# A change to a kernel

A Trainium2 kernel in Tile. Each change is traced through the code before it is run; then its result is given, and at the end why.

## The inputs

From the reference program:

~~~python
D_MODEL = 1024
BATCH = 1
SEQ = 256
DEPTH = 2
POOL_WINDOWS = (2, 4, 8, 16)
N_POOL_GROUPS = len(POOL_WINDOWS)
POOL_WIDTH = D_MODEL // 2
POOL_GROUP = POOL_WIDTH // N_POOL_GROUPS
RET_HEADS = 4
RET_QK_DIM = 64
RET_V_DIM = 128
RET_WIDTH = RET_HEADS * RET_V_DIM
RET_CHUNK = 128
ROPE_BASE = 10000.0
AB_SPLITS = (POOL_WIDTH,
             POOL_WIDTH + RET_HEADS * RET_QK_DIM,
             POOL_WIDTH + 2 * RET_HEADS * RET_QK_DIM,
             POOL_WIDTH + 2 * RET_HEADS * RET_QK_DIM + RET_WIDTH)
AB_IN = POOL_WIDTH + 2 * RET_HEADS * RET_QK_DIM + 2 * RET_WIDTH
AB_OUT_IN = POOL_WIDTH + RET_WIDTH
HGRN_HEADS = 8
HGRN_EXPAND = 128
HGRN_FDIM = HGRN_HEADS * HGRN_EXPAND
HGRN_V_DIM = D_MODEL // HGRN_HEADS
HGRN_CHUNK = 32
C_SPLITS = (HGRN_FDIM, 2 * HGRN_FDIM, 2 * HGRN_FDIM + D_MODEL)
C_IN = 2 * HGRN_FDIM + 2 * D_MODEL
PEER_HEADS = 8
PEER_NKEYS = 128
PEER_EXPERTS = PEER_NKEYS * PEER_NKEYS
PEER_KEY_DIM = 256
PEER_HALF = PEER_KEY_DIM // 2
def setup_inputs(seed=0):
    out = dict(first_inputs(seed))
    for name, value in second_inputs(seed + 1).items():
        if name != "x":
            out[name + "_2"] = value
    return out
def setup_inputs(seed=0):
    import zlib
    import numpy as np
    out = dict(_drawn_inputs(seed))
    spreads = {}
    factors = {'pool_scale': 3.306, 'ret_norm_g': 3.698, 'hgrn_norm_g': 4.118}
    for name, (base, spread) in spreads.items():
        noise = np.random.default_rng([zlib.crc32(name.encode()), seed]).standard_normal(out[name].shape)
        drawn = base * np.exp(spread * noise) if base else spread * noise
        out[name] = jnp.asarray(drawn.astype(out[name].dtype))
    for name, factor in factors.items():
        out[name] = (out[name] * factor).astype(out[name].dtype)
    return out
~~~

## The kernel

This version passes the check below. Parts that the changes do not touch are left out, as marked.

~~~python
import math
from contextlib import ExitStack, nullcontext
import numpy as np
import concourse.bass as bass
import concourse.tile as tile
from concourse import mybir
from concourse.masks import make_identity
from concourse._compat import with_exitstack
F32 = mybir.dt.float32
F32R = mybir.dt.float32r
F16 = mybir.dt.float16
U32 = mybir.dt.uint32
AF = mybir.ActivationFunctionType
ALU = mybir.AluOpType
AX = mybir.AxisListType.X
P = 128
T = 256
NT = 2
D = 1024
KT = D // P
META = 16
L = META + T
NCHUNK = 64
HEADS = 8
TOPK = 16
ALPHA = 4 ** 0.25
LN_EPS = 1e-5
EPS = 1e-6
LOWEST = -3.0e38
TG = 8
GSCALE = 1024.0
URGENT = 400
POOL_EVERY = 3
TAIL = 4
NEXT = 1
BG_TOP = 1250
BG_GATE = 1250
HALVES = slice(0, 512), slice(512, 1024)
class Kern:
    def __init__(self, ctx, tc, a):
        self.tc, self.nc, self.a = tc, tc.nc, a
        pool = lambda name, bufs, **kw: ctx.enter_context(tc.tile_pool(name=name, bufs=bufs, **kw))
# ... lines 43 to 54 left out
        self.ident = self.const.tile([P, P], F32, name="ident")
        make_identity(nc, self.ident)
        self.eps_ln = self.const.tile([P, 1], F32, name="eps_ln")
        nc.vector.memset(self.eps_ln, LN_EPS)
        self.eps_rms = self.const.tile([P, 1], F32, name="eps_rms")
        nc.vector.memset(self.eps_rms, EPS)
    def tables(self):
        nc = self.nc
        self.iota_h = self.const.tile([P, P], F16, name="iota_h")
        self.iota16 = self.const.tile([P, TOPK], F32, name="iota16")
        nc.gpsimd.dma_start(out=self.iota16, in_=self.a["c_iota"][0:TOPK].partition_broadcast(P))
        ior = self.ring.tile([P, T], F32, tag="ch", name="ior", bufs=4)[:, :P]
        nc.gpsimd.dma_start(out=ior, in_=self.a["c_iota"].partition_broadcast(P))
        nc.gpsimd.tensor_copy(self.iota_h, ior)
    def mm(self):
        return self.pmm.tile([P, 512], F32, tag="mm", name="mm")
    def acc(self):
        return [self.pacc.tile([P, 512], F32, tag="acc", name="acc") for _ in range(2)]
    def slot(self):
        return Carve(self.slots.tile([P, 8192], F32, tag="slot", name="slot"))
    def xsplit_tiles(self):
        xh = self.xt.tile([P, KT, L], F32R, tag="xh", name="xh")
        xl = self.xt.tile([P, KT, L], F32R, tag="xl", name="xl")
        return xh, xl
    def tick(self):
        for g in list(self.queue):
            if next(g, self) is self:
                self.queue.remove(g)
    def drain(self):
        while self.queue:
            self.tick()
    def paced(self, work, budget):
        credit = 0.0
        while True:
            credit += budget
            with self.tc.issue_after(self.last.ins):
                while credit > 0:
                    c = next(work, self)
                    if c is self:
                        return
                    if not c:
# ... lines 96 to 99 left out
    def behind(self, ins):
        return self.tc.issue_after(ins.ins) if ins is not None else nullcontext()
    def later(self, work):
        while True:
            with self.behind(self.last), self.behind(self.last_hi), self.behind(self.last_load):
                if next(work, self) is self:
                    return
            yield
    def split(self, hi, lo, src, scale=None):
        nc = self.nc
        if scale is None:
            self.last_copy = nc.scalar.copy(hi, src)
            return nc.vector.tensor_sub(lo, src, hi)
        else:
            nc.scalar.activation(hi, src, AF.Copy, scale=scale)
            return nc.vector.scalar_tensor_tensor(lo, src, scale, hi.bitcast(F32), op0=ALU.mult, op1=ALU.subtract)
    def feed(self, plan):
        self.pool_every = 0
        def pieces():
            n = 0
            for dram, ends in plan:
                for c in range(dram.shape[0]):
                    r = self.ring.tile([P, 1024], F32, tag="raw", name="raw", bufs=4)
# ... lines 123 to 127 left out
                    else:
                        hi = self.ring.tile([P, 1024], F32R, tag="hi", name="hi", bufs=3)
                        lo = self.ring.tile([P, 1024], F32R, tag="lo", name="lo", bufs=3)
                    self.last_load = self.nc.sync.dma_start(out=r, in_=dram[c])
                    n += 1
                    if self.pool_every and n % self.pool_every == 0:
                        self.nc.scalar.copy(hi, r)
                        self.nc.gpsimd.tensor_sub(lo, r, hi)
                    else:
                        self.last = self.split(hi, lo, r)
                        self.last_hi = self.last_copy
                    yield hi, lo
        self.pieces = pieces()
        self.ahead = []
    def look(self, n, after=None):
        with ExitStack() as st:
            if after is not None:
                st.enter_context(self.tc.issue_after(after.ins))
            while len(self.ahead) < n:
                self.ahead.append(next(self.pieces, None))
    def wsplit(self, k=None):
        self.look(3)
        t = self.ahead.pop(0)
        return t if k is None else tuple(x.rearrange("p (k n) -> p k n", k=k) for x in t)
    def to_dmajor(self, xh, xl, src, off, rows, scale_cols=None):
        nc = self.nc
        n = src.shape[-1] // P
        per = min(512 // rows, n)
        last = None
        for k0 in range(0, n, per):
            ps = self.mm()
            m = min(per, n - k0)
            for i in range(m):
                k = k0 + i
                nc.tensor.transpose(ps[:, i * rows:(i + 1) * rows], src[:, k * P:(k + 1) * P],
                                    self.ident[:rows, :rows])
            if scale_cols is None:
                v = ps[:, :m * rows].rearrange("p (k t) -> p k t", k=m)
                last = self.split(xh[:, k0:k0 + m, off:off + rows], xl[:, k0:k0 + m, off:off + rows], v)
            else:
                for i in range(m):
                    k = k0 + i
                    last = self.split(xh[:, k, off:off + rows], xl[:, k, off:off + rows],
                                      ps[:, i * rows:(i + 1) * rows], scale=scale_cols[:, k:k + 1])
        return last
    def mm3(self, out, lhs, rhs, first, last):
        (ah, al), (bh, bl) = lhs, rhs
        nc = self.nc
        nc.tensor.matmul(out, ah, bh, start=first, stop=False)
        nc.tensor.matmul(out, ah, bl, start=False, stop=False)
        return nc.tensor.matmul(out, al, bh, start=False, stop=last)
    def bcast_row(self, out, dram_row):
        self.nc.sync.dma_start(out=out, in_=dram_row.partition_broadcast(P))
    def rstd(self, out, var, eps, scale=1.0):
        nc = self.nc
        self.last_sqrt = nc.scalar.activation(out, var, AF.Sqrt, bias=eps[:out.shape[0]], scale=scale)
        nc.vector.reciprocal(out, out)
    def preload_sqrt(self):
        t = self.small.tile([P, 1], F32, name="warm")
        self.tc.keep_in_program_order(self.nc.scalar.activation(t, self.eps_ln, AF.Sqrt))
    def moments(self, src, rows=P):
        nc = self.nc
        st = self.small.tile([P, 2, 6], F32, name="st")
        for i in range(2):
            nc.vector.bn_stats(out=st[:rows, i], in_=src[:, i * 512:(i + 1) * 512])
        mv = self.small.tile([P, 2], F32, name="mv")
        nc.vector.bn_aggr(out=mv[:rows], in_=st[:rows].rearrange("p a b -> p (a b)"))
        return mv
    def scale_rows(self, y, src, tb, scale, row, op):
        nc = self.nc
        if tb:
            return nc.vector.scalar_tensor_tensor(y, src, scale, row, op0=ALU.mult, op1=op)
        nc.scalar.mul(y, src, scale)
        return nc.gpsimd.tensor_tensor(y, y, row, op=op)
    def turn(self, x, n, after):
        for tb in range(NT):
            with self.behind(after), self.behind(self.last_sqrt), self.behind(self.last_mm):
                for i, e in enumerate(HALVES):
                    last = self.to_dmajor(x[0][:, 4 * i:], x[1][:, 4 * i:], n[:, tb, e], META + tb * P, P)
        self.look(3, last)
        return last
    def layer_norm(self, h, pre, gb, x, then=None, n=None):
        nc = self.nc
        st = [self.small.tile([P, 2, 6], F32, name="st") for _ in range(NT)]
        def add(tb, i):
            hv = h[:, tb, HALVES[i]]
            nc.vector.scalar_tensor_tensor(hv, hv, ALPHA, pre[tb][i], op0=ALU.mult, op1=ALU.add)
            return nc.vector.bn_stats(out=st[tb][:, i], in_=hv)
        def scale(tb):
            mv = self.small.tile([P, 2], F32, name="mv")
            rs = self.small.tile([P, 1], F32, name="rs")
            nc.vector.bn_aggr(out=mv, in_=st[tb].rearrange("p a b -> p (a b)"))
            self.last_sqrt = nc.scalar.activation(rs, mv[:, 1:2], AF.Sqrt, bias=self.eps_ln)
            last = None
            for i, e in enumerate(HALVES):
                hv = h[:, tb, e]
                with self.behind(last if tb else None):
                    nc.vector.scalar_tensor_tensor(hv, hv, mv[:, 0:1], gb[:, 0, e], op0=ALU.subtract, op1=ALU.mult)
                if i == 0:
                    nc.vector.reciprocal(rs, rs)
                last = self.scale_rows(hv, hv, tb, rs, gb[:, 1, e], ALU.add)
            return last
        with self.tc.high_priority(URGENT):
            for i in range(2):
                add(0, i)
            scale(0)
            for i in range(2):
                first = add(1, i)
            if then:
                with self.behind(first):
                    then(0)
            last = scale(1)
            if then:
                last = then(1)
            return self.turn(x, h if n is None else n, last)
    def rms_norm(self, h, row, n, tb):
        nc = self.nc
        ss = self.small.tile([P, 2], F32, name="ss2")
        for i, e in enumerate(HALVES):
            nc.scalar.activation(n[:, tb, e], h[:, tb, e], AF.Square, accum_out=ss[:, i:i + 1])
        rs = self.small.tile([P, 1], F32, name="rs")
        nc.vector.tensor_add(rs, ss[:, 0:1], ss[:, 1:2])
        self.rstd(rs, rs, self.eps_rms, scale=1.0 / D)
        for e in HALVES:
            last = self.scale_rows(n[:, tb, e], h[:, tb, e], tb, rs, row[:, e], ALU.mult)
        return last
    def rms_scale(self, src, rows=P):
        nc = self.nc
        mv = self.moments(src, rows)
        rs = self.small.tile([P, 1], F32, name="rs")
        nc.vector.scalar_tensor_tensor(rs[:rows], mv[:rows, 0:1], mv[:rows, 0:1], mv[:rows, 1:2],
                                       op0=ALU.mult, op1=ALU.add)
        self.rstd(rs[:rows], rs[:rows], self.eps_rms)
        return rs
    def load_rows(self, w, *rows):
        t = w.take([len(rows), D])
        for i, r in enumerate(rows):
            self.bcast_row(t[:, i], r)
        return t
    def spill(self, h):
        d = self.dram.tile([P, NT, D], F32, tag="h", name="hd")
        self.nc.gpsimd.dma_start(out=d, in_=h)
        return d
    def reload(self, w, d):
        h = w.take([NT, D])
        self.nc.gpsimd.dma_start(out=h, in_=d)
        return h
    def opening(self, groups):
        n = [len(g[1]) for g in groups]
        at = [0] * len(groups)
        for part in range(3):
            for i, (out, terms) in enumerate(groups):
                for a, b, p in terms:
                    if p == part:
                        self.nc.tensor.matmul(out, a, b, start=at[i] == 0, stop=at[i] == n[i] - 1)
                        at[i] += 1
    def first_tok(self, xh, xl):
        ps = [self.mm()[:, :256] for _ in range(NT)]
        ws = [self.wsplit(4) for _ in range(2)]
        groups = []
        for tb in range(NT):
            t = slice(META + tb * P, META + (tb + 1) * P)
            terms = []
            for k in range(KT):
# ... lines 292 to 297 left out
        return ps
    def first_dm(self, xh, xl, off):
        groups = []
        for _ in range(2):
            hi, lo = self.wsplit(KT)
            terms = []
            for k in range(KT):
                terms += [(hi[:, k], xh[:, k, off:], 0), (hi[:, k], xl[:, k, off:], 1), (lo[:, k], xh[:, k, off:], 2)]
            groups.append((self.mm()[:, :L - off], terms))
        self.opening(groups)
        self.tick()
        self.tick()
        return [g[0] for g in groups]
    def proj_tok(self, xh, xl):
        ps = [self.mm()[:, :256] for _ in range(NT)]
        for kk in range(0, KT, 4):
            hi, lo = self.wsplit(4)
            for tb in range(NT):
                t = slice(META + tb * P, META + (tb + 1) * P)
                for i in range(4):
                    k = kk + i
                    self.mm3(ps[tb], (xh[:, k, t], xl[:, k, t]), (hi[:, i], lo[:, i]), k == 0, k == KT - 1)
            self.tick()
        return ps
    def proj_dm(self, xh, xl, off):
        hi, lo = self.wsplit(KT)
        ps = self.mm()[:, :L - off]
        for k in range(KT):
            self.mm3(ps, (hi[:, k], lo[:, k]), (xh[:, k, off:], xl[:, k, off:]), k == 0, k == KT - 1)
        self.tick()
        return ps
    def out_rows(self, n, y, accs, after=lambda k: None):
        def row(yk, w, tb, m, k):
            t, e = slice(tb * P, (tb + 1) * P), slice(m * 512, (m + 1) * 512)
            return self.mm3(accs[tb][m], (yk[0][:, t], yk[1][:, t]), (w[0][:, e], w[1][:, e]), k == 0, k == n - 1)
        nxt = y(0)
        for k in range(n - TAIL):
            cur, nxt = nxt, y(k + 1)
            w = self.wsplit()
            for tb in range(NT):
                for m in range(2):
                    row(cur, w, tb, m, k)
            self.tick()
            after(k)
        ys = [nxt] + [y(k) for k in range(n - TAIL + 1, n)]
        self.look(TAIL + NEXT)
        ws = [self.ahead.pop(0) for _ in range(TAIL)]
        for tb in range(NT):
            for m in range(2):
                for i in range(TAIL):
                    self.last_mm = row(ys[i], ws[i], tb, m, n - TAIL + i)
    def peer(self, xh, xl, keys, late):
        nc = self.nc
# ... lines 351 to 359 left out
        S = sc.take([HEADS, NT, 2, P])
        V = sc.take([NT, HEADS, 2, TOPK])
        I = sc.take([NT, HEADS, 2, TOPK]).bitcast(U32)
# ... lines 363 to 366 left out
        trs = self.res.tile([P, 4, T, 2], F16, tag="trs", name="trs")
        def top16(vals, idx, src, wk):
            n = 340 if src.shape[-1] > P else 210
            nc.vector.max(out=vals[:, 0:8], in_=src)
            yield n
            nc.vector.max_index(out=idx[:, 0:8], in_max=vals[:, 0:8], in_values=src)
            yield n
            nc.vector.match_replace(out=wk, in_to_replace=vals[:, 0:8], in_values=src, imm_value=LOWEST)
            yield n
            nc.vector.max(out=vals[:, 8:16], in_=wk)
            yield n
            nc.vector.max_index(out=idx[:, 8:16], in_max=vals[:, 8:16], in_values=wk)
            yield n
        def abreast(gens):
            while gens:
                for g in list(gens):
                    c = next(g, self)
                    if c is self:
                        gens.remove(g)
                    else:
                        yield c
        def retrieve(h):
            yield from abreast([top16(V[:, tb, h, p], I[:, tb, h, p], S[:, h, tb, p], work[:, tb, p])
                                for tb in range(NT) for p in range(2)])
            for tb in range(NT):
                nc.vector.tensor_add(cand[:, tb], V[:, tb, h, 0].unsqueeze(2).to_broadcast([P, TOPK, TOPK]),
                                     V[:, tb, h, 1].unsqueeze(1).to_broadcast([P, TOPK, TOPK]))
                yield 340
            yield from abreast([top16(best[:, tb, h], pos[:, tb, h], cand[:, tb].rearrange("p a b -> p (a b)"),
                                      work[:, tb].rearrange("p a b -> p (a b)")) for tb in range(NT)])
        def finish(tb):
            f, kt, eqt, itt = dec[:, tb], ku[:, tb], eq[:, tb], it[:, tb]
            g = f[:, 2].rearrange("p (h k) -> p h k", h=HEADS)
            sm = self.small.tile([P, HEADS, 1], F32, tag="sm", name="sm")
# ... lines 401 to 440 left out
        def retrieval():
            for h in range(HEADS):
                while len(ready) <= h:
                    yield 0
                yield from retrieve(h)
            yield from abreast([finish(0), finish(1)])
        def similar(h, q):
            qs = qsb[h % 2]
            for i in range(2):
                nc.scalar.copy(qs[:, i], q[i])
            yield
            s = self.mm().rearrange("p (t i n) -> p t i n", t=NT, i=2)
            for tb in range(NT):
                for p in range(2):
                    nc.tensor.matmul(s[:, tb, p], qs[:, p, tb * P:(tb + 1) * P], keysT[:, h, p], start=True, stop=True)
            nc.scalar.copy(S[:, h], s)
            ready.append(h)
        def product():
            ps = self.mm().rearrange("p (i t) -> p i t", i=2)
            for i in range(2):
                hi, lo = self.wsplit(KT)
                for k in range(KT):
                    self.mm3(ps[:, i], (hi[:, k], lo[:, k]), (xh[:, k, META:], xl[:, k, META:]), k == 0, k == KT - 1)
                self.tick()
            return ps
# ... lines 466 to 475 left out
        def scores(c):
            q, j = divmod(2 * c, 32)
            if j == 0:
                act[q] = self.slot().take([32, T])
            ps = product()
            nc.scalar.activation(act[q][:, j:j + 2], ps, AF.Gelu)
        def paired(v):
            return v.rearrange("p t (a b) -> p t a b", b=2)
        def each(i, ts, n):
            return trs[:, i, ts].unsqueeze(2).to_broadcast([P, TG, n // 2, 2])
        def columns_of(a, b):
            return paired(self.iota_h[:, a:b].unsqueeze(1).to_broadcast([P, TG, b - a]))
        def onehots(hf, tg):
            ts = slice(tg * TG, (tg + 1) * TG)
            oh2 = self.ohp.tile([P, TG, P], F16, tag="oh2", name="oh2")
            g = self.ohp.tile([P, TG, 2, 64], F16, tag="g", name="g")
            hi, lo = paired(g[:, :, 0]), paired(g[:, :, 1])
            nc.vector.tensor_tensor(hi, columns_of(hf * 64, (hf + 1) * 64), each(0, ts, 64), op=ALU.is_equal)
            nc.vector.tensor_tensor(paired(oh2), columns_of(0, P), each(1, ts, P), op=ALU.is_equal)
            nc.vector.tensor_tensor(lo, hi, each(3, ts, 64), op=ALU.mult)
            nc.vector.tensor_tensor(hi, hi, each(2, ts, 64), op=ALU.mult)
            return ts, oh2, g
        def apply(hf, ts, oh2, g):
            G = self.mm().rearrange("p (t j) -> p t j", t=TG)
            for t in range(TG):
                for i in range(2):
                    nc.tensor.matmul(G[:, t], oh2[:, t], g[:, t, i], start=i == 0, stop=i == 1)
            for q in range(2):
                v = act[2 * hf + q][:, :, ts]
                nc.vector.scalar_tensor_tensor(v, G[:, :, q * 32:(q + 1) * 32].rearrange("p t j -> p j t"),
                                               1.0 / GSCALE, v, op0=ALU.mult, op1=ALU.mult)
        def gates(hf):
            last = None
            for tg in range(T // TG + 1):
                cur = onehots(hf, tg) if tg < T // TG else None
                yield 1700
                if last:
                    apply(hf, *last)
                    yield 700
                last = cur
        def coef(e):
            q, j = divmod(e, 32)
            ch = self.ring.tile([P, T], F32R, tag="ch", name="ch", bufs=4)
            cl = self.ring.tile([P, T], F32R, tag="cl", name="cl", bufs=4)
            self.split(ch, cl, act[q][:, j])
            return ch, cl
# ... lines 522 to 529 left out
        accs = [self.acc() for _ in range(NT)]
        def after(e):
            if e == NCHUNK - 3:
                self.drain()
            if e == 40:
                self.queue.append(self.later(late(accs)))
            if e == 2 * NCHUNK - 8:
                self.preload_sqrt()
        self.out_rows(2 * NCHUNK, coef, accs, after)
        return accs
    def mixer_ab(self, xh, xl):
        nc, a = self.nc, self.a
        A, B, Y = self.slot(), self.slot(), self.slot()
# ... lines 543 to 559 left out
        def rotate(dst, ps, tb):
            hv = lambda t: t.rearrange("p (h e i) -> p h e i", h=4, e=2)
            t = tmp[:, tb]
            for e in range(2):
                nc.vector.tensor_mul(hv(t)[:, :, e], hv(ps)[:, :, 1 - e],
                                     rot[:, 1, tb, e * 32:(e + 1) * 32].unsqueeze(1).to_broadcast([P, 4, 32]))
            d = dst.rearrange("p (h i) -> p h i", h=4)
            nc.vector.tensor_mul(d, ps.rearrange("p (h i) -> p h i", h=4),
                                 rot[:, 0, tb].unsqueeze(1).to_broadcast([P, 4, 64]))
            nc.vector.tensor_add(dst, dst, t)
        def retention():
            for i in range(2):
# ... lines 572 to 574 left out
                for hp in range(2):
                    pt = self.mm()[:64].rearrange("p (h t) -> p h t", h=2)
                    for h in range(2):
                        for tb in range(NT):
                            s = (2 * hp + h) * 64
                            nc.tensor.transpose(pt[:, h, tb * P:(tb + 1) * P], qk[:, i, tb, s:s + 64], self.ident)
                    nc.scalar.copy(qT[:64, i, 2 * hp:2 * hp + 2], pt)
            yield
            for h in range(4):
                ps = self.mm()
                nc.tensor.matmul(ps[:, :T], qT[:64, 1, h, :P], qT[:64, 0, h], start=True, stop=True)
                nc.tensor.matmul(ps[:, T:384], qT[:64, 1, h, P:], qT[:64, 0, h, P:], start=True, stop=True)
                nc.vector.tensor_mul(sc[:, h, :T], ps[:, :T], dec[:, h])
                nc.vector.tensor_mul(sc[:, h, T:], ps[:, T:384], dec[:, h, :P])
# ... lines 589 to 594 left out
            for tb in range(NT):
                o = oa[tb]
                for h in range(4):
                    e = slice(h * P, (h + 1) * P)
                    if tb == 0:
                        nc.tensor.matmul(o[:, e], sc[:, h, :P], v[:, 0, e], start=True, stop=True)
                    else:
                        nc.tensor.matmul(o[:, e], sc[:, h, P:T], v[:, 0, e], start=True, stop=False)
                        nc.tensor.matmul(o[:, e], sc[:, h, T:], v[:, 1, e], start=False, stop=True)
                yield
                st = self.small.tile([P, 4, 6], F32, name="hst")
                mv = self.small.tile([P, 4, 2], F32, name="hmv")
                rs = self.small.tile([P, 4, 1], F32, name="hrs")
                for h in range(4):
                    nc.vector.bn_stats(out=st[:, h], in_=o[:, h * P:(h + 1) * P])
                for h in range(4):
                    nc.vector.bn_aggr(out=mv[:, h], in_=st[:, h])
                self.rstd(rs, mv[:, :, 1:2], self.eps_ln)
                for h in range(4):
                    e = slice(h * P, (h + 1) * P)
                    nc.vector.tensor_scalar(yb[:, tb, e], o[:, e], mv[:, h, 0:1], rs[:, h],
                                            op0=ALU.subtract, op1=ALU.mult)
        def pooling():
# ... lines 618 to 620 left out
            for g in range(4):
                p = self.mm()[:, :T]
                nc.tensor.matmul(p, u[:, 0, g * P:(g + 1) * P], band[:, g, :T], start=True, stop=False)
                nc.tensor.matmul(p[:, P:], u[:, 1, g * P:(g + 1) * P], band[:, g, T:], start=False, stop=True)
                nc.scalar.copy(pT[:, g], p)
                if g % 2:
                    yield
            for g in range(4):
                ps = self.mm()[:, :T]
                nc.tensor.matmul(ps, pw[:, g], pT[:, g], start=True, stop=True)
                self.split(yt[:, 0, g], yt[:, 1, g], ps, scale=col[:, g:g + 1])
        self.queue += [retention(), pooling()]
        for c in range(8):
            ps = self.proj_tok(xh, xl) if c else self.first_tok(xh, xl)
            for tb in range(NT):
                half = slice((c % 2) * 256, (c % 2 + 1) * 256)
                if c < 2:
                    rotate(qk[:, c, tb], ps[tb], tb)
                elif c < 4:
                    nc.scalar.copy(v[:, tb, half], ps[tb])
                elif c < 6:
                    nc.scalar.copy(u[:, tb, half], ps[tb])
                else:
                    nc.scalar.activation(sg[:, tb, half], ps[tb], AF.Silu)
            done.append(c)
# ... lines 646 to 650 left out
        for tb in range(NT):
            nc.vector.tensor_mul(yb[:, tb], yb[:, tb], sg[:, tb])
        def after(k):
            if k == 0:
                for tb in range(NT):
                    self.to_dmajor(yt[:, 0, 4:], yt[:, 1, 4:], yb[:, tb], tb * P, P, scale_cols=col[:, 4:])
                self.preload_sqrt()
        self.out_rows(KT, lambda k: (yt[:, 0, k], yt[:, 1, k]), accs, after)
        return accs
    def lower_bounds(self, lo_b):
        nc = self.nc
        c = self.small.tile([P, 4, KT], F32, name="lbc", bufs=1)
# ... lines 663 to 665 left out
        for i in range(2):
            nc.vector.tensor_sub(c[:, i], c[:, i], m)
        yield
        nc.scalar.activation(c[:, 0:2], c[:, 0:2], AF.Exp)
        yield
        nc.vector.tensor_add(m, c[:, 0], c[:, 1])
        nc.vector.reciprocal(m, m)
        for i in range(2):
            nc.vector.tensor_mul(c[:, i], c[:, i], m)
        yield
        nc.vector.tensor_add(m, c[:, 0], c[:, 1])
        nc.vector.tensor_sub(m, m, c[:, 0])
        nc.vector.tensor_scalar(c[:, 3], m, -1.0, 1.0, op0=ALU.mult, op1=ALU.add)
        yield
        d = self.dram.tile([2, D], F32, tag="lb", name="lb")
        nc.gpsimd.dma_start(out=d.rearrange("i (p k) -> p i k", p=P), in_=c[:, 2:4])
        for i in range(2):
            self.bcast_row(lo_b[:, i], d[i])
    def mixer_c(self, xh, xl, lo_b, w):
        nc, a = self.nc, self.a
        A, C, S = self.slot(), self.slot(), self.slot()
        v4 = w.take([2, NT, 4, P])
        v = A.take([NT, D])
        f = A.take([NT, D])
        ktok = A.take([NT, D])
        logf = A.take([NT, D])
        eb = C.take([HEADS, T])
        kin = C.take([HEADS, T])
        qin = C.take([HEADS, T])
        kout = C.take([NT, D])
        st = S.take([HEADS, 7, P])
        ble = S.take([P])
        bgt = S.take([P])
        cm = S.take([4])
        col = S.take([KT])
        scb = S.take([2, NT * P])
        nc.scalar.dma_start(out=ble, in_=a["c_ble"])
        nc.scalar.dma_start(out=bgt, in_=a["c_bgt"])
        nc.scalar.dma_start(out=cm, in_=a["c_cm"])
        nc.scalar.dma_start(out=col, in_=a["c_col"])
        bleu = ble.bitcast(U32)
        nc.gpsimd.memset(scb, 0.0)
        stt = self.small.tile([P, NT, HEADS, 6], F32, name="cst", bufs=1)
        mv = self.small.tile([P, NT, HEADS, 2], F32, name="cmv", bufs=1)
        ss = self.small.tile([P, NT, HEADS, 1], F32, name="css", bufs=1)
        got = {"f": 0, "i": 0, "q": 0}
        os = [self.acc() for _ in range(NT)]
        def decays():
            while got["f"] < 4:
                yield
            for tb in range(NT):
                nc.scalar.activation(logf[:, tb], f[:, tb], AF.Ln)
            yield
            for c in range(4):
                ps = self.mm().rearrange("p (h t) -> p h t", h=2)
                for i in range(2):
                    for tb in range(NT):
                        e = slice((2 * c + i) * P, (2 * c + i + 1) * P)
                        nc.tensor.matmul(ps[:, i, tb * P:(tb + 1) * P], logf[:, tb, e], ble, start=True, stop=True)
                nc.scalar.activation(eb[:, 2 * c:2 * c + 2], ps, AF.Exp)
                nc.scalar.activation(kin[:, 2 * c:2 * c + 2], ps, AF.Exp, scale=-1.0)
                m, tb = divmod(c, 2)
                n = slice(m * 512, (m + 1) * 512)
                ps = self.mm()
                nc.tensor.matmul(ps, bgt, logf[:, tb, n], start=True, stop=True)
                nc.scalar.activation(kout[:, tb, n], ps, AF.Exp)
                nc.vector.tensor_mul(kout[:, tb, n], kout[:, tb, n], ktok[:, tb, n])
                yield
                ps = self.mm().rearrange("p (h t) -> p h t", h=2)
                for i in range(2):
                    for tb in range(NT):
                        e = slice((2 * c + i) * P, (2 * c + i + 1) * P)
                        nc.tensor.transpose(ps[:, i, tb * P:(tb + 1) * P], ktok[:, tb, e], self.ident)
                nc.vector.tensor_mul(kin[:, 2 * c:2 * c + 2], ps, kin[:, 2 * c:2 * c + 2])
                got["k"] = c + 1
                yield
        def states(hd):
            e = slice(hd * P, (hd + 1) * P)
            vm = v4[:, hd % 2]
            for tb in range(NT):
                for j in range(4):
                    nc.vector.tensor_scalar_mul(vm[:, tb, j], v[:, tb, e], cm[:, j:j + 1])
            yield
            for tb in range(NT):
                kv = self.mm().rearrange("p (j e) -> p j e", j=4)
                nc.tensor.matmul(kv, kout[:, tb, e], vm[:, tb], start=True, stop=True)
                yield
                for j in range(4):
                    n = 4 * tb + j
                    if n == 0:
                        nc.scalar.copy(st[:, hd, 0], kv[:, j])
                    elif n < 7:
                        nc.vector.scalar_tensor_tensor(st[:, hd, n], st[:, hd, n - 1],
                                                       eb[:, hd, 32 * n + 31:32 * n + 32], kv[:, j],
                                                       op0=ALU.mult, op1=ALU.add)
        def attend(hd):
            e = slice(hd * P, (hd + 1) * P)
            ps = self.mm()[:, :T].rearrange("p (b t) -> p b t", b=NT)
            for tb in range(NT):
                t = slice(tb * P, (tb + 1) * P)
                nc.tensor.matmul(ps[:, tb], kin[:, hd, t], qin[:, hd, t], start=True, stop=True)
            sc = scb[:, hd % 2].rearrange("p (b t) -> p b t", b=NT)
            nc.vector.copy_predicated(sc, bleu.unsqueeze(1).to_broadcast([P, NT, P]), ps)
            yield
            for tb in range(NT):
                o = os[tb][hd // 4]
                e4 = slice(hd % 4 * P, (hd % 4 + 1) * P)
                nc.tensor.matmul(o[:, e4], sc[:, tb], v[:, tb, e], start=True, stop=False, skip_group_check=True)
                for j in range(4):
                    n = 4 * tb + j
                    if n:
                        nc.tensor.matmul(o[32 * j:32 * j + 32, e4], qin[:, hd, 32 * n:32 * n + 32], st[:, hd, n - 1],
                                         start=False, stop=True, skip_group_check=True, tile_position=(0, 32 * j))
            yield
            for tb in range(NT):
                nc.vector.bn_stats(out=stt[:, tb, hd], in_=os[tb][hd // 4][:, hd % 4 * P:(hd % 4 + 1) * P])
            for tb in range(NT):
                nc.vector.bn_aggr(out=mv[:, tb, hd], in_=stt[:, tb, hd])
        def state_lane(odd):
            for hd in range(odd, HEADS, 2):
                while got["i"] <= hd // 2 or got.get("k", 0) <= 2 * (hd // 4) + 1:
                    yield
                yield from states(hd)
                yield
                got["s", odd] = hd + 1
        def attend_lane(odd):
            for hd in range(odd, HEADS, 2):
                while got["q"] <= hd or got.get(("s", hd % 2), 0) <= hd or got.get("k", 0) <= hd // 2:
                    yield
                yield from attend(hd)
        self.queue += [decays(), state_lane(0), state_lane(1), attend_lane(0), attend_lane(1)]
        for c in range(4):
            ps = self.proj_tok(xh, xl) if c else self.first_tok(xh, xl)
            n = slice(c * 256, (c + 1) * 256)
            for tb in range(NT):
                ft = f[:, tb, n]
                nc.scalar.activation(ft, ps[tb], AF.Sigmoid)
                nc.vector.tensor_mul(ft, ft, lo_b[:, 1, n])
                nc.vector.tensor_add(ft, ft, lo_b[:, 0, n])
                nc.vector.tensor_scalar(ktok[:, tb, n], ft, -1.0, 1.0, op0=ALU.mult, op1=ALU.add)
            got["f"] += 1
        for c in range(4):
            ps = self.proj_tok(xh, xl)
            n = slice(c * 256, (c + 1) * 256)
            for tb in range(NT):
                nc.scalar.copy(v[:, tb, n], ps[tb])
            got["i"] += 1
        for hd in range(HEADS):
            ps = self.proj_dm(xh, xl, META)
            nc.vector.tensor_mul(qin[:, hd], ps, eb[:, hd])
            got["q"] += 1
        sg = f
        for c in range(4):
            ps = self.proj_tok(xh, xl)
            n = slice(c * 256, (c + 1) * 256)
            for tb in range(NT):
                nc.scalar.activation(sg[:, tb, n], ps[tb], AF.Silu)
# ... lines 823 to 827 left out
        def y(hd):
            e = slice(hd * P, (hd + 1) * P)
            ps = self.mm()[:, :T]
            for tb in range(NT):
                nc.vector.scalar_tensor_tensor(sg[:, tb, e], os[tb][hd // 4][:, hd % 4 * P:(hd % 4 + 1) * P], ss[:, tb, hd], sg[:, tb, e],
                                               op0=ALU.mult, op1=ALU.mult)
                nc.tensor.transpose(ps[:, tb * P:(tb + 1) * P], sg[:, tb, e], self.ident)
            self.split(yh[:, hd, META:], yl[:, hd, META:], ps, scale=col[:, hd:hd + 1])
        for hd in range(HEADS):
            y(hd)
        accs = [self.acc() for _ in range(NT)]
        self.out_rows(KT, lambda k: (yh[:, k, META:], yl[:, k, META:]), accs)
        return accs
    def mixer_ssd(self, xh, xl):
        nc, a = self.nc, self.a
        H, G, W = 24, 4, 384
        A, B, C, E = self.slot(), self.slot(), self.slot(), self.slot()
# ... lines 845 to 864 left out
        yo = E.take([2, W])
        row = E.take([3, H])
        dtm = E.take([3, H])
        av = E.take([3, H])
# ... lines 869 to 874 left out
        wdt2 = [self.ring.tile([P, T], F32R, tag=t, name=t, bufs=4)[:, :KT * H].rearrange("p (k n) -> p k n", k=KT)
# ... lines 876 to 886 left out
        rows = [META, P, P]
# ... lines 888 to 938 left out
        def heads(t):
            return t.rearrange("p (h i) -> p h i", i=64)
        def per_head(t, n):
            return t.unsqueeze(2).to_broadcast([t.shape[0], n, 64])
        def turn(m, x):
            yield
            pt = self.mm()
            for tb in range(NT):
                nc.tensor.transpose(pt[:, tb * P:(tb + 1) * P], x[:, sl[1 + tb]], self.ident)
            nc.tensor.transpose(pt[:META, T:T + P], x[:, :META], self.ident)
            ptv = pt[:, :T].rearrange("p (b c) -> p b c", b=NT)
            if m < 4:
                e = slice(m * P, (m + 1) * P)
                nc.scalar.copy(Bt[:, 1:, e], ptv)
                nc.scalar.copy(Bt[:META, 0, e], pt[:META, T:T + P])
            else:
                e = slice((m - 8) * P, (m - 7) * P)
                nc.scalar.copy(xs[:, :, e], ptv)
                nc.scalar.copy(xsm[:META, e], pt[:META, T:T + P])
                got["x"] += 1
# ... lines 959 to 1007 left out
        def prepare_lane():
            for g in range(G):
                while got["x"] < 3 * (g + 1) or not got["dt"]:
                    yield
                yield from prepare(g)
        def lane(tb):
            for g in range(G):
                while got["s"] <= g:
                    yield
                yield from unit(g, tb)
                got[f"u{tb}"] = g + 1
        rs = self.small.tile([P, NT, G, 1], F32, name="grs", bufs=1)
        mv = self.small.tile([P, NT, G, 2], F32, name="gmv", bufs=1)
        st = self.small.tile([P, NT, G, 6], F32, name="gst", bufs=1)
        def close_lane():
            for g in range(G):
# ... lines 1024 to 1029 left out
                for tb in range(NT):
                    nc.vector.bn_aggr(out=mv[:, tb, g], in_=st[:, tb, g])
                r, m0, m1 = rs[:, :, g], mv[:, :, g, 0:1], mv[:, :, g, 1:2]
                nc.vector.tensor_mul(r, m0, m0)
# ... lines 1034 to 1042 left out
        for m in range(20):
            if m == 17:
                self.pool_every = 0
            ps = self.proj_dm(xh, xl, 0) if m > 1 else first[m]
            cv = cvr[m % 2]
            nc.scalar.activation(cv, ps, AF.Identity, scale=cw[:, m, 3:4], bias=cw[:, m, 4:5])
            for j in range(1, 4):
                nc.vector.scalar_tensor_tensor(cv[:, j:], ps[:, :L - j], cw[:, m, 3 - j:4 - j], cv[:, j:],
                                               op0=ALU.mult, op1=ALU.add)
            x = Cd[:, m - 4] if 4 <= m < 8 else Bd[:, m] if m < 4 else xst[m % 2]
            nc.scalar.activation(x, cv, AF.Silu)
            if m < 4 or m >= 8:
                self.queue.insert(0, turn(m, x))
        for j in range(4):
            nc.scalar.copy(scx[:, j], self.proj_dm(xh, xl, 0))
        for j in range(4):
            nc.vector.tensor_mul(scx[:, j], self.proj_dm(xh, xl, 0), scx[:, j])
# ... lines 1060 to 1076 left out
        for tb in range(NT):
            self.to_dmajor(yh, yl, y[:, tb, :D], META + tb * P, P, scale_cols=col)
        self.drain()
        yt = self.slot().take([2, KT, T]).bitcast(F32R)
        def after(k):
            if k == 0:
                for tb in range(NT):
                    self.to_dmajor(yt[:, 0], yt[:, 1], y[:, tb, D:], tb * P, P, scale_cols=col[:, 8:])
                for j in range(4):
                    self.split(yt[:, 0, 4 + j], yt[:, 1, 4 + j], scx[:, j, META:])
                self.preload_sqrt()
        self.out_rows(2 * KT, lambda k: (yh[:, k, META:], yl[:, k, META:]) if k < KT else (yt[:, 0, k - KT], yt[:, 1, k - KT]),
                      accs, after)
        return accs
class Carve:
    def __init__(self, t):
        self.t, self.at = t, 0
    def take(self, shape):
        n = math.prod(shape)
        assert self.at + n <= 8192, (self.at, n)
        v = self.t[:, self.at:self.at + n]
        self.at += n
        if len(shape) == 1:
            return v
        names = "abcd"[:len(shape)]
        pat = f"p ({' '.join(names)}) -> p {' '.join(names)}"
        return v.rearrange(pat, **dict(zip(names, shape)))
def cols_k(w):
    n = w.shape[1] // P
    return np.ascontiguousarray(w.reshape(KT, P, n, P).transpose(2, 1, 0, 3)).reshape(n, P, D)
def halves_k(w):
    n = w.shape[1] // 256
    return np.ascontiguousarray(w.reshape(2, 4, P, n, 256).transpose(3, 0, 2, 1, 4)).reshape(2 * n, P, D)
def rows_k(w):
    return np.ascontiguousarray(w).reshape(-1, P, D)
def keys_t(k):
    return np.ascontiguousarray(k.transpose(3, 0, 1, 2))
def shape_constants():
    i = np.arange(P)
    t = np.arange(T)
    f32 = np.float32
    inv = f32(1.0) / (f32(10000.0) ** np.linspace(0.0, 1.0, 32, dtype=f32))
    ang = t.astype(f32)[:, None] * inv[None, :].astype(f32)
    cos, sin = np.cos(ang).astype(f32), np.sin(ang).astype(f32)
    rot = np.stack([np.concatenate([cos, cos], 1), np.concatenate([-sin, sin], 1)])
    lg = np.log1p(-np.exp2(-5.0 - np.arange(4.0)))
    diff = t[None, :] - i[:, None]
    dec = np.where(diff[:, None] >= 0, 0.125 * np.exp(lg[None, :, None] * np.maximum(diff[:, None], 0)), 0.0)
    band = []
    for w in (2, 4, 8, 16):
        s, u = t[:, None], t[None, :]
        m = np.where((u >= s) & (u - s < w), 1.0 / np.minimum(u + 1, w), 0.0) - (u == s)
        band.append(np.concatenate([m[:P], m[P:, P:]], axis=1))
    same = i[:, None] // 32 == i[None, :] // 32
    le, gt = i[:, None] <= i[None, :], i[:, None] > i[None, :]
    return {
        "c_iota": i.astype(f32),
        "c_rot": np.ascontiguousarray(rot.reshape(2, NT, P, 64).transpose(2, 0, 1, 3)),
        "c_dec": dec.astype(f32),
        "c_band": np.ascontiguousarray(np.stack(band, axis=1).astype(f32)),
        "c_ble": (same & le).astype(f32),
        "c_bgt": (same & gt).astype(f32),
        "c_cm": (i[:, None] // 32 == np.arange(4)[None, :]).astype(f32),
        "c_tri": np.stack([le, gt], axis=1).astype(f32),
    }
def columns(x):
    return np.ascontiguousarray(x.reshape(-1, P).T)
def layouts(i):
    i = {k: np.asarray(v) for k, v in i.items()}
    cat = np.concatenate
    ab = i["ab_w_in"][0]
    c = i["c_w_in"][0]
    w = i["w_in_2"][0]
    z, xbc, dt, sc = np.split(w, [1536, 4096, 4120], axis=1)
    scb, scc, scx = np.split(sc, 3, axis=1)
    cw, cb = i["conv_ssd_w_2"][0], i["conv_ssd_b_2"][0]
    order = cat([np.arange(1536, 2560), np.arange(1536)])
    cw = cat([cw, cb[None]])[:, order]
    out = dict(shape_constants())
    out.update(
        x=i["x"][0],
        ab_in=halves_k(cat([ab[:, 512:1536], ab[:, :512], ab[:, 1536:]], axis=1)),
        pool_w=np.ascontiguousarray(i["pool_w"][0].transpose(1, 0, 2)),
        ab_col=columns(cat([i["pool_scale"][0], i["ret_norm_g"][0]])),
        ab_out=rows_k(i["ab_w_out"][0]),
# ... lines 1162 to 1171 left out
        ssd_z=halves_k(z),
        w_dt=np.ascontiguousarray(dt.reshape(KT, P, 24).transpose(1, 0, 2)),
        conv_w=np.ascontiguousarray(cw.reshape(5, 20, P).transpose(2, 1, 0)),
        conv_sc=np.ascontiguousarray(i["conv_sc_w_2"][0].reshape(3, 4, P).transpose(2, 1, 0)),
        dt_bias_2=i["dt_bias_2"], a_log_2=i["a_log_2"], d_skip_2=i["d_skip_2"],
        ssd_col=columns(i["ssd_norm_w_2"][0]),
# ... lines 1178 to 1186 left out
PLAN = ("ab_in ab_out wq0 ut0 vt0 c_fi c_q c_g c_out wq1 ut1 vt1 ssd_in ssd_z ssd_out wq2 ut2 vt2").split()
ENDS = ("ab_out", "vt0", "c_out", "vt1", "ssd_out", "vt2")
@with_exitstack
def build(ctx, tc, a, out):
    nc = tc.nc
    K = Kern(ctx, tc, a)
    w = K.slot()
    h = w.take([NT, D])
    for tb in range(NT):
        for i in range(2):
            e = slice(i * 512, (i + 1) * 512)
            nc.sync.dma_start(out=h[:, tb, e], in_=a["x"][tb * P:(tb + 1) * P, e])
    x = K.xsplit_tiles()
    K.to_dmajor(*x, h[:, 0], META, P)
    K.feed([(a[n], n in ENDS) for n in PLAN])
    with K.behind(K.last_copy):
        K.look(2)
    K.to_dmajor(*x, h[:, 1], META + P, P)
    K.tables()
    gb = w.take([2, D])
    def rows():
        for _ in range(10):
            yield
        for i, n in enumerate(("ln_g", "ln_b")):
            K.bcast_row(gb[:, i], a[n][0, 0])
    K.queue.append(K.later(rows()))
    pre = K.mixer_ab(*x)
    x = K.xsplit_tiles()
    K.layer_norm(h, pre, gb, x)
    hd = K.spill(h)
    kept = {}
    def before_c(accs):
        w = kept["w"] = K.slot()
        kept["gb"] = K.load_rows(w, a["ln_g"][0, 1], a["ln_b"][0, 1])
        kept["lb"] = w.take([2, D])
        kept["h"] = K.reload(w, hd)
        yield from K.lower_bounds(kept["lb"])
    pre = K.peer(*x, a["keys0"], before_c)
    w, h = kept["w"], kept["h"]
    x = K.xsplit_tiles()
    K.layer_norm(h, pre, kept["gb"], x)
    pre = K.mixer_c(*x, kept["lb"], w)
    gb = kept["gb"]
    for i, n in enumerate(("ln_g", "ln_b")):
        K.bcast_row(gb[:, i], a[n][1, 0])
    x = K.xsplit_tiles()
    K.layer_norm(h, pre, gb, x)
    hd = K.spill(h)
    def before_ssd(accs):
        w = kept["w"] = K.slot()
        kept["gb"] = K.load_rows(w, a["ln_g"][1, 1], a["ln_b"][1, 1])
        row = kept["row"] = K.load_rows(w, a["g_mix_2"][0])
        mt = kept["n"] = w.take([NT, D])
        mt = mt[:, 0]
        mT = kept["mT"] = w.take([KT, META])
        nc.scalar.dma_start(out=mt[:META], in_=a["meta"])
        kept["h"] = K.reload(w, hd)
        yield
        yield
        rs = K.rms_scale(mt[:META], META)
        nc.vector.scalar_tensor_tensor(mt[:META], mt[:META], rs[:META], row[:META, 0], op0=ALU.mult, op1=ALU.mult)
        yield
        ps = K.mm()
        for k in range(KT):
            nc.tensor.transpose(ps[:, k * META:(k + 1) * META], mt[:META, k * P:(k + 1) * P], K.ident[:META, :META])
        nc.scalar.copy(mT, ps[:, :KT * META].rearrange("p (k t) -> p k t", k=KT))
    pre = K.peer(*x, a["keys1"], before_ssd)
    h = kept["h"]
    x = K.xsplit_tiles()
    n = kept["n"]
    last = K.layer_norm(h, pre, kept["gb"], x, then=lambda tb: K.rms_norm(h, kept["row"][:, 0], n, tb), n=n)
    with K.behind(last), K.behind(K.last_copy):
        K.split(x[0][:, :, :META], x[1][:, :, :META], kept["mT"])
    hd = K.spill(h)
    pre = K.mixer_ssd(*x)
    w = K.slot()
    row = K.load_rows(w, a["g_ffn_2"][0])
    h = K.reload(w, hd)
    n = w.take([NT, D])
    x = K.xsplit_tiles()
    with tc.high_priority(URGENT):
        for tb in range(NT):
            for i, e in enumerate(HALVES):
                nc.vector.tensor_add(h[:, tb, e], h[:, tb, e], pre[tb][i])
            last = K.rms_norm(h, row[:, 0], n, tb)
        K.turn(x, n, last)
    hd = K.spill(h)
    def before_end(accs):
        w = kept["w"] = K.slot()
        kept["row"] = K.load_rows(w, a["g_final_2"])
        kept["h"] = K.reload(w, hd)
        yield
    pre = K.peer(*x, a["keys2"], before_end)
    h, row = kept["h"], kept["row"]
    n = kept["w"].take([NT, D])
    for tb in range(NT):
        for i, e in enumerate(HALVES):
            nc.vector.tensor_add(h[:, tb, e], h[:, tb, e], pre[tb][i])
        K.rms_norm(h, row[:, 0], n, tb)
        for e in HALVES:
            nc.sync.dma_start(out=out[tb * P:(tb + 1) * P, e], in_=n[:, tb, e])
def kernel(**inputs):
    import concourse.bacc as bacc
    from concourse.bass_utils import run_bass_kernel_spmd
    nc = bacc.Bacc("TRN2", target_bir_lowering=False, num_devices=1)
    arrays = layouts(inputs)
    a = {k: nc.dram_tensor(k, v.shape, mybir.dt.from_np(v.dtype), kind="ExternalInput").ap()
         for k, v in arrays.items()}
    out = nc.dram_tensor("out", (T, D), F32, kind="ExternalOutput").ap()
    with tile.TileContext(nc) as tc:
        build(tc, a, out)
    r = run_bass_kernel_spmd(nc, [arrays], core_ids=[0])
    return np.asarray(r.results[0]["out"]).reshape(1, T, D)
~~~

## The check

Each version is built for the chip and then run in the instruction-level simulator with its race detector on. The run must end, and the outputs must be finite and agree with the reference within bounds. A version can fail by a data race, a semaphore race, a deadlock, NaN or inf, wrong values, a read of memory that it has not written, or a refusal by the build. The simulator fills memory that was never written with NaN and refuses most reads of bytes that still belong to an earlier tile. Tile gives a tile its slot at its first write; tiles of one tag take their slots in the order in which the code first writes them, while other ready work may be reordered; a deadlock over slots is found when the kernel is built. The race detector takes semaphore waits and drains, with what follows from them, as order. Queue order serves between TensorE's matmuls and transposes, except in the row-tile case below; on another engine it does not order a compute instruction's write after an earlier compute instruction's read, whatever the distance. It also counts as data races, when nothing orders them, two engines on one PSUM bank and 32-partition quadrant, reads included; two matmuls from different row tiles of one tiling mode into one bank and quadrant; and two Pool instructions in which different Q7 cores both read or both write the same 16 partitions, the cores being counted from each operand's start partition. A wait on an engine's compute instruction covers its earlier compute instructions. Most reads of SBUF or PSUM bytes last written under another tensor's name are refused, padding included.

## Change 1, to the kernel above

~~~diff
--- before.py
+++ after.py
@@ -681,10 +681,9 @@
         nc.gpsimd.dma_start(out=d.rearrange("i (p k) -> p i k", p=P), in_=c[:, 2:4])
         for i in range(2):
             self.bcast_row(lo_b[:, i], d[i])
-    def mixer_c(self, xh, xl, lo_b, w):
+    def mixer_c(self, xh, xl, lo_b):
         nc, a = self.nc, self.a
         A, C, S = self.slot(), self.slot(), self.slot()
-        v4 = w.take([2, NT, 4, P])
         v = A.take([NT, D])
         f = A.take([NT, D])
         ktok = A.take([NT, D])
@@ -696,12 +695,10 @@
         st = S.take([HEADS, 7, P])
         ble = S.take([P])
         bgt = S.take([P])
-        cm = S.take([4])
         col = S.take([KT])
         scb = S.take([2, NT * P])
         nc.scalar.dma_start(out=ble, in_=a["c_ble"])
         nc.scalar.dma_start(out=bgt, in_=a["c_bgt"])
-        nc.scalar.dma_start(out=cm, in_=a["c_cm"])
         nc.scalar.dma_start(out=col, in_=a["c_col"])
         bleu = ble.bitcast(U32)
         nc.gpsimd.memset(scb, 0.0)
@@ -741,22 +738,21 @@
                 yield
         def states(hd):
             e = slice(hd * P, (hd + 1) * P)
-            vm = v4[:, hd % 2]
-            for tb in range(NT):
+            for tb in range(NT):
+                kv = [self.mm()[:, :T].rearrange("p (j e) -> p j e", j=2) for _ in range(2)]
                 for j in range(4):
-                    nc.vector.tensor_scalar_mul(vm[:, tb, j], v[:, tb, e], cm[:, j:j + 1])
-            yield
-            for tb in range(NT):
-                kv = self.mm().rearrange("p (j e) -> p j e", j=4)
-                nc.tensor.matmul(kv, kout[:, tb, e], vm[:, tb], start=True, stop=True)
+                    r = slice(32 * j, 32 * j + 32)
+                    nc.tensor.matmul(kv[j % 2][:, j // 2], kout[r, tb, e], v[r, tb, e], start=True, stop=True,
+                                     tile_position=(32 * j, 0))
                 yield
                 for j in range(4):
                     n = 4 * tb + j
+                    s = kv[j % 2][:, j // 2]
                     if n == 0:
-                        nc.scalar.copy(st[:, hd, 0], kv[:, j])
+                        nc.scalar.copy(st[:, hd, 0], s)
                     elif n < 7:
                         nc.vector.scalar_tensor_tensor(st[:, hd, n], st[:, hd, n - 1],
-                                                       eb[:, hd, 32 * n + 31:32 * n + 32], kv[:, j],
+                                                       eb[:, hd, 32 * n + 31:32 * n + 32], s,
                                                        op0=ALU.mult, op1=ALU.add)
         def attend(hd):
             e = slice(hd * P, (hd + 1) * P)
@@ -1136,7 +1132,6 @@
         "c_band": np.ascontiguousarray(np.stack(band, axis=1).astype(f32)),
         "c_ble": (same & le).astype(f32),
         "c_bgt": (same & gt).astype(f32),
-        "c_cm": (i[:, None] // 32 == np.arange(4)[None, :]).astype(f32),
         "c_tri": np.stack([le, gt], axis=1).astype(f32),
     }
 def columns(x):
@@ -1225,7 +1220,7 @@
     w, h = kept["w"], kept["h"]
     x = K.xsplit_tiles()
     K.layer_norm(h, pre, kept["gb"], x)
-    pre = K.mixer_c(*x, kept["lb"], w)
+    pre = K.mixer_c(*x, kept["lb"])
     gb = kept["gb"]
     for i, n in enumerate(("ln_g", "ln_b")):
         K.bcast_row(gb[:, i], a[n][1, 0])
~~~

### Trace

1. The hunks in order.
 - Hunk 1: `mixer_c` loses argument `w`; the view `v4` of `w` (2*NT*4*P = 2048 words) is no longer taken.
 - Hunk 2: `cm` (4 words in slot S) and its load on the scalar queue go.
 - Hunk 3: in `states`, the masked copies `vm`, their `yield` and the K=128, N=512 matmul go. Two tag-`mm` tiles per `tb` now receive four matmuls with `tile_position=(32 * j, 0)`, and the readers take `s = kv[j % 2][:, j // 2]`.
 - Hunk 4: `c_cm` leaves `shape_constants`.
 - Hunk 5: the call site drops `w`.

2. Hunks 1 and 5: signature and call agree, with `def mixer_c(self, xh, xl, lo_b)` against `K.mixer_c(*x, kept["lb"])`. Slot `w` still carries `gb` (2048 words), `lb` (2048) and `h` (2048), each written in `before_c`. Nothing printed reads the 2048 words that `v4` occupied. The views shrink, so `Carve.take` stays within 8192.

3. Hunks 2 and 4: does a read of `cm` remain? Its only printed reader was `tensor_scalar_mul(..., cm[:, j:j + 1])`, deleted in hunk 3. Lines 823 to 827 of `mixer_c` are left out and cannot be checked. `col` and `scb` move by 4 words in S: st 7168, ble 128, bgt 128, col 8, scb 512, a sum of 7944 of 8192. Starts stay 4-byte multiples. `a` is built from the array keys, so a missing `c_cm` matters only to a reader of it, and none is printed.

4. Hunk 3, values. Before, `vm[:, tb, j]` was `v` with rows outside 32j..32j+31 zeroed, so column block j of kv was the sum over those 32 rows of kout^T v. Now `kout[r, tb, e]` is [32, 128] and `v[r, tb, e]` is [32, 128]; the contraction runs over exactly the same 32 rows. The output is [128, 128], placed in block `j // 2` of tile `j % 2`. For j=0: tile 0, columns 0..127. j=1: tile 1, columns 0..127. j=2: tile 0, columns 128..255. j=3: tile 1, columns 128..255. The readers use the same index. Trips n=0 (ACT copy), n=1..6 (VectorE) and n=7 (unread) are as before, so the arithmetic agrees.

5. Legality of operands. Row starts 0, 32, 64, 96 for both operands match `32 * j`, output starts at partition 0, and the column position is 0. The Trainium skill's TensorE page allows small-K slices at partitions 32i in distinct row groups. Operands are F32 in SBUF, output F32 in PSUM, 128 columns in one bank. `kout` and `v` are written before: `state_lane` holds until `got["i"] > hd // 2` and `got["k"] > 2 * (hd // 4) + 1`. For hd=0 this means k at least 2, so kout for m=0, both tb, exists, and v chunk 0 exists. For hd=7, k=4 and i=4. Reads of unwritten bytes do not arise.

6. Do the `has_written` bits spoil a result? j=2 has start=True into tile 0's bank and clears the bits over the whole bank in all four quadrants. j=0's group is already complete with its single matmul, so no later matmul needs its bits; data stays. Accumulation is intact.

7. Do slots run out? Each `states` step now takes two `mm` tiles where it took one. A mid-projection tick comes with two projection tiles open in `proj_tok`. The pool's buf count is in the left-out `__init__`. The accumulators take four tiles per `acc` pair, which suggests four banks remain for `mm`. Two projection tiles plus two kv tiles would fit four. The other lane's kv pair comes next and needs the first pair read: its readers are VectorE and ACT work depending on `st`, `eb` and the kv matmuls already issued, none of them on the stalled matmuls. Ready work may go ahead, so those release. A deadlock is not shown by the printed code.

8. Who orders the four matmuls? Tile 0 and tile 1 are separate live tiles, hence separate banks. Take tb=0: j=0 is row tile 0 writing bank X, partitions 0..127; j=1 is row tile 32 writing bank Y; j=2 is row tile 64 writing bank X, partitions 0..127; j=3 is row tile 96 writing bank Y. Pairs (0,2) and (1,3) share a bank in all four quadrants and come from different row tiles of the same 32-row mode. Disjoint columns do not help: the Trainium skill's PSUM page says that different row tiles cannot access one bank at once and that software has to synchronise them, with error 1004 measured at 4 or more columns per matmul; here there are 128.

9. Does something between j=0 and j=2 close that? The only instruction of the loop between them is j=1, another row tile into another bank. All three sit on TensorE, where Tile adds no semaphore between two matmuls that write one tile: it gives queue order only, and queue order does not serve across row tiles. A wait that j=1 may carry for its slot concerns earlier readers of that slot and says nothing of j=0's completion. j=2's first-write wait is already met by j=0. The `yield` comes after all four, so no reader stands between either. The alternation over two banks separates neighbours (0,1), (1,2), (2,3) but leaves pairs (0,2) and (1,3) open.

10. The other row-tile neighbours. `attend` uses `tile_position=(0, 32 * j)`, column tiles into distinct partitions 32j..32j+31, each in its own quadrant of `o`; that code is untouched. For tb=1 the kv tiles are fresh, and a reused slot waits on its readers. Readers of kv on ACT (n=0) and VectorE (n=1..3): n=0 and n=2 read one bank from two engines, but st[1] depends on the copy of st[0] and st[2] on st[1], which orders ACT first.

11. Weighing. Steps 2 to 7 leave values, space and initialisation sound as far as printed. Step 9 leaves an unordered pair of row-tile writes in one bank and quadrant, in each of the 16 (hd, tb) trips, independent of schedule. The check counts that as a data race. Forecast: the race detector reports the j=0 and j=2 matmuls of `states` in one PSUM bank.

Verdict before the run: it fails with a data race (chance of passing: 6 in 100).

### Result

The version failed with a data race.

~~~text
PsumBankConflict: PSUM bank conflict (core 0): PE WRITE(mm_10870) and the earlier PE WRITE(mm_10870) both use PSUM bank 6, partitions 0-31, and nothing orders them: the earlier instruction is PE instruction #7993 and engine PE is only synchronized with PE instructions through #7964. PSUM collision: two Tensor Engine matmuls from different row tiles (stationary operands at SBUF partitions 0 and 64, tiling mode 32x128) write the same PSUM bank quadrant (partitions 0-127 and 0-127) without ordering. The PE array runs different row tiles of one tiling mode concurrently; on trn2 this is NRT error 1004 (PSUM_COLLISION) at 4 or more fp32 columns per matmul and silently wrong sums at 1-2 columns.
Prior Instruction I-10872 :  PE Matmult wait:S[Activation_49]>=610 out=[dt.float32@mm_10870_set:[[512, 128], [1, 128]]] in=[dt.float32@slot_10386_set:[[8192, 32], [1, 128]], dt.float32@slot_10387_set+6144:[[8192, 32], [1, 128]]] start_tensor_calc=True stop_tensor_calc=True tile_size=(32, 128) tile_position=(0, 0) 
Current Instruction I-10874 :  PE Matmult out=[dt.float32@mm_10870_set+128:[[512, 128], [1, 128]]] in=[dt.float32@slot_10386_set+524288:[[8192, 32], [1, 128]], dt.float32@slot_10387_set+530432:[[8192, 32], [1, 128]]] start_tensor_calc=True stop_tensor_calc=True tile_size=(32, 128) tile_position=(64, 0)  update:S[PE_49]+=2
~~~

## Trying a fix

Step 9 found this fault. Instructions I-10872 and I-10874 are its j=0 and j=2 matmuls: row positions 0 and 64, both in `mm_10870`, bank 6, columns 0 and 128. PE was synchronized only through #7964, before #7993. Pair (1,3) has the same slip.

~~~diff
--- before.py
+++ after.py
@@ -740,13 +740,11 @@
             e = slice(hd * P, (hd + 1) * P)
             for tb in range(NT):
-                kv = [self.mm()[:, :T].rearrange("p (j e) -> p j e", j=2) for _ in range(2)]
-                for j in range(4):
+                yield
+                for j in range(4 - tb):
+                    n = 4 * tb + j
                     r = slice(32 * j, 32 * j + 32)
-                    nc.tensor.matmul(kv[j % 2][:, j // 2], kout[r, tb, e], v[r, tb, e], start=True, stop=True,
+                    s = self.mm()[:, :P]
+                    nc.tensor.matmul(s, kout[r, tb, e], v[r, tb, e], start=True, stop=True,
                                      tile_position=(32 * j, 0))
-                yield
-                for j in range(4):
-                    n = 4 * tb + j
-                    s = kv[j % 2][:, j // 2]
                     if n == 0:
                         nc.scalar.copy(st[:, hd, 0], s)
~~~

Each row tile gets its own bank, and a reused slot makes the next matmul wait for the earlier tile's reader. The unread n=7 product goes. Seven `mm` tiles per head replace four, but each is read at once, so slot deadlock is unlikely. The two yields per head remain. A risk is left in the changed scheduling and in the left-out lines. Chance of passing: 88 in 100.

The patched version passed the check.

The pass shows that the row-tile matmuls, four for tb=0 and three for tb=1, each in its own `mm` tile and each read before its slot is written again, leave no reported race or slot deadlock; it was not run on a chip. In `states`, a row-tile matmul does not wait for the reader of the row-tile matmul before it unless it takes that tile's slot. The patch cures the fault and keeps the mask-free K=32 form. It gives up the packing of two products into one tile, the unread n=7 product and the `yield` between matmuls and readers. Dropping n=7 was not tested alone.

## Why change 1 failed

The deciding rule stands in the check and in the Trainium skill's PSUM page: different row tiles may not access one bank together, and software must synchronise them. Before the change each `kv` came from one K=128 matmul over masked copies, with no `tile_position`, so there was no pair of row tiles. A chip would be harmed too if the two overlap: the page measured error 1004 at 4 or more fp32 columns, and here there are 128.

The trace in hindsight. Steps 8 and 9 decided it, and both hold. The message does not reach pair (1, 3), which has the same form. The sums hold too: S takes 7944 of 8192 words, `w` without `v4` holds 6144, and there are 8 x 2 = 16 trips.

Step 7 rested on a guess at the `mm` buffer count in the left-out `__init__`; the failing version did build, so no slot deadlock was found there. Step 3 left lines 823 to 827 unchecked. The patched version passes without `cm` and `c_cm`, so nothing left out needs them. The failing run did not compare the values argued in step 4; the patched version, with the same 32-row products for n=0 to 6, agrees with the reference within bounds.

To carry over. When one K=128 matmul is split into 32-row tiles, list every pair of row tiles that writes one PSUM bank and quadrant, not only neighbours in issue order. Alternating over two banks still leaves j and j+2 together, and queue order does not serve there. Such a pair is sound only when the later matmul waits for something that follows the earlier one's completion, such as a reader of its tile, or when an explicit drain on TensorE stands between the two.
